# A change to a kernel

A Trainium2 kernel in raw Bass. Each change is traced through the code before it is run; then its result is given, and at the end why.

## The inputs

From the reference program:

~~~python
D_MODEL = 1024
BATCH = 1
SEQ = 512
DEPTH = 1
HG_HEADS = 4
HG_DIM = 128
HG_WIDTH = HG_HEADS * HG_DIM
HG_CHUNK = 64
AT_HEADS = 8
AT_KV_GROUPS = 2
AT_HEAD_DIM = 64
AT_WIDTH = AT_HEADS * AT_HEAD_DIM
AT_KV_WIDTH = AT_KV_GROUPS * AT_HEAD_DIM
Q_LORA = 256
IDX_HEADS = 8
IDX_DIM = 64
TOPK_MAX = 256
Q_BLOCK = 128
REL_BUCKETS = 32
REL_MAX_DIST = 128
D_FF = 4 * D_MODEL
EPS = 1e-6
IN_WIDTHS = (HG_WIDTH, HG_WIDTH, HG_WIDTH, HG_WIDTH,
             Q_LORA, AT_KV_WIDTH, AT_KV_WIDTH,
             IDX_DIM, IDX_HEADS,
             D_MODEL, D_MODEL)
IN_COLS = sum(IN_WIDTHS)
kernel_name = "hybrid_hgrn2_dsa_gated_block"
_drawn_inputs = setup_inputs
def setup_inputs(seed: int = 0) -> dict:
    key = jax.random.key(seed)
    ks = jax.random.split(key, 20)
    f32 = jnp.float32
    def w(k, shape, fan_in):
        return jax.random.normal(k, shape, f32) * (fan_in ** -0.5)
    def gain(k, shape):
        return 1.0 + 0.02 * jax.random.normal(k, shape, f32)
    return {
        "x": jax.random.normal(ks[0], (BATCH, SEQ, D_MODEL), f32),
        "attn_norm_g": gain(ks[1], (DEPTH, D_MODEL)),
        "w_in": w(ks[2], (DEPTH, D_MODEL, IN_COLS), D_MODEL),
        "hgrn_lb_logits": jax.random.normal(ks[3], (DEPTH + 1, HG_WIDTH), f32),
        "hgrn_norm_g": gain(ks[4], (DEPTH, HG_WIDTH)),
        "w_up_hgrn": w(ks[5], (DEPTH, HG_WIDTH, D_MODEL), HG_WIDTH),
        "q_norm_g": gain(ks[6], (DEPTH, Q_LORA)),
        "w_uq": w(ks[7], (DEPTH, Q_LORA, AT_WIDTH), Q_LORA),
        "w_iq": w(ks[8], (DEPTH, Q_LORA, IDX_HEADS * IDX_DIM), Q_LORA),
        "idx_k_norm_g": gain(ks[9], (DEPTH, IDX_DIM)),
        "idx_k_norm_b": 0.02 * jax.random.normal(ks[10], (DEPTH, IDX_DIM), f32),
        "rel_bias": 0.5 * jax.random.normal(ks[11], (REL_BUCKETS, AT_HEADS), f32),
        "w_up_attn": w(ks[12], (DEPTH, AT_WIDTH, D_MODEL), AT_WIDTH),
        "w_o": w(ks[13], (DEPTH, D_MODEL, D_MODEL), D_MODEL),
        "mlp_norm_g": gain(ks[14], (DEPTH, D_MODEL)),
        "w_mlp_in": w(ks[15], (DEPTH, D_MODEL, D_FF), D_MODEL),
        "w_mlp_out": w(ks[16], (DEPTH, D_FF, D_MODEL), D_FF),
        "final_norm_g": gain(ks[17], (D_MODEL,)),
    }
def setup_inputs(seed=0):
    import zlib
    import numpy as np
    out = dict(_drawn_inputs(seed))
    spreads = {}
    factors = {'hgrn_norm_g': 8.0,
     'q_norm_g': 6.429,
     'idx_k_norm_g': 6.682,
     'idx_k_norm_b': 7.197,
     'mlp_norm_g': 3.286,
     'final_norm_g': 2.863}
    for name, (base, spread) in spreads.items():
        noise = np.random.default_rng([zlib.crc32(name.encode()), seed]).standard_normal(out[name].shape)
        drawn = base * np.exp(spread * noise) if base else spread * noise
        out[name] = __import__('jax').numpy.asarray(drawn.astype(out[name].dtype))
    for name, factor in factors.items():
        out[name] = (out[name] * factor).astype(out[name].dtype)
    return out
~~~

## The kernel

This version passes the check below. Parts that the changes do not touch are left out, as marked.

~~~python
from contextlib import ExitStack
import numpy as np
import concourse.bass as bass
from concourse import mybir
F32 = mybir.dt.float32
F32R = mybir.dt.float32r
I32 = mybir.dt.int32
ALU = mybir.AluOpType
ACT = mybir.ActivationFunctionType
AX = mybir.AxisListType
P = 128
T = 512
D = 1024
NT = T // P
KD_ = D // P
HG = 4
HGW = HG * P
C = P
LEVELS = 7
AH, DH = 8, 64
GR = 2
QL = 256
IH = 8
TOPK = 128
BUCKETS = 32
F = 4 * D
EPS = 1e-6
NEG = -1.0e30
FILL = -3.0e38
TAKEN = -3.4e38
SLAB = 1024
SLOTS = 4
AHEAD = 3
PLAN = ([("hf", j) for j in range(4)] + [("hq", j) for j in range(4)] + [("c0", j) for j in range(4)]
# ... lines 35 to 37 left out
NPLAN = len(PLAN)
FB = 512
NFB = F // FB
PER_FB = 8
NSLAB = NPLAN + NFB * PER_FB
AT_SLAB = {k: n for n, k in reversed(list(enumerate(PLAN)))}
K_IDENT, K_MASK, K_RESET, K_CAUSAL = 0, P, P + LEVELS * 64, P + LEVELS * 64 + T
K_FLIP = K_CAUSAL + P
K_COLS = K_FLIP + P
V_ATTN, V_MLP, V_Q, V_HG, V_LB0, V_LB1, V_IKG, V_IKB = 0, 8, 16, 18, 22, 26, 30, 31
V_COLS = 32
PRODUCTS = (1, 7, 4, 5, 6, 3, 2)
WIN = 2 * P
TI = T - P
BT_LEN = P + WIN
def build(nc, x, slabs, vecs, consts, onehot, rel_bias, final_g, out):
    with ExitStack() as ctx:
        at = [0]
        base = 16512
        def place(name, off_kb, cols, dt=F32, rows=P):
            return nc.alloc_sbuf_tensor_at(name, [rows, cols], dt, offset=base + int(off_kb * 1024))
        def sem(name):
            return ctx.enter_context(nc.semaphore(name))
        raw = [place(f"raw{s}", 4 * s, SLAB) for s in range(SLOTS)]
        whi = [place(f"whi{s}", 16 + 4 * s, SLAB, F32R) for s in range(SLOTS)]
        wlo = [place(f"wlo{s}", 32 + 4 * s, SLAB, F32R) for s in range(SLOTS)]
# ... lines 64 to 109 left out
        thb = place("thb", 153, KD_ * T)
        mxh = place("mxh", 88, KD_ * T, F32R)
        mxl = place("mxl", 129, KD_ * T, F32R)
        y = place("y", 153, NT * D)
        ys = place("ys", 113, NT * D)
        hh = place("hh", 169, 4 * T, F32R)
        hl = place("hl", 177, 4 * T, F32R)
        rt = [place(f"rt{i}", 185 + 2 * i, T) for i in range(2)]
        hv = place("hv", 136, 4 * T)
        br = {"11": place("br11", 88, SLAB), "12": place("br12", 92, SLAB),
              "21": place("br21", 96, SLAB), "22": place("br22", 100, SLAB)}
        acc = {p: place(f"acc{p}", 104 + 4 * i, SLAB) for i, p in enumerate((1, 4, 5, 6, 3))}
        wt1, wt2 = place("wt1", 145, SLAB), place("wt2", 149, SLAB)
        wt4 = place("wt4", 203.5, SLAB)
        sa, sb, sx = place("sa", 189, T), place("sb", 191, T), place("sx", 197.5, T)
        ah = [place(f"ah{i}", 169 + 2 * i if i < 4 else 116 + 2 * i, T, F32R) for i in range(7)]
        al = [place(f"al{i}", 177 + 2 * i if i < 4 else 122 + 2 * i, T, F32R) for i in range(7)]
        fg = place("fg", 193, D)
        z = place("z", 185, 512)
        junk = place("junk", 203.5, T)
        wide = place("wide", 189, D)
        mskb = place("mskb", 205.5, LEVELS * 64)
        ssx, rsx = small[:, 250:255], small[:, 4:8]
        ssq, rsq = small[:, 8:12], small[:, 12:16]
        mv, rik = small[:, 16:24], small[:, 24:28]
        wix = small[:, 28:60]
        lb, oml = small[:, 60:64], small[:, 64:68]
        ghg = small[:, 68:72]
        sso, rso = small[:, 72:88], small[:, 88:104]
        nmx, esum = small[:, 104:136], small[:, 136:168]
        mx8 = small[:, 168:192]
        bst = small[:, 192:216]
        mhalf = small[:, 216:220]
        lbd = small[:, 220:224]
        resum = small[:, 224:226]
        ssy, rsy = small[:, 226:230], small[:, 230:234]
        ssf, rsf = small[:, 234:238], small[:, 238:242]
        ssg, r2y = small[:, 242:246], small[:, 246:250]
        ident = cst[:, K_IDENT:K_IDENT + P]
        reset = cst[:, K_RESET:K_RESET + T]
        causal = cst[:, K_CAUSAL:K_CAUSAL + P]
        bank = [ctx.enter_context(nc.psum_tensor(f"bank{b}", [P, 512], F32)) for b in range(8)]
        scratch = nc.dram_tensor("bias_rows", [AH, P, BT_LEN], F32).ap()
        raw_in = [sem(f"raw_in{s}") for s in range(SLOTS)]
        br_in = {k: sem(f"br_in{k}") for k in br}
        hi_done, lo_done, lop_done, slab_used = sem("hi_done"), sem("lo_done"), sem("lop_done"), sem("slab_used")
        full = [sem(f"full{b}") for b in range(8)]
        free = [sem(f"free{b}") for b in range(8)]
        const_in, fg_in, y_in, out_done = sem("const_in"), sem("fg_in"), sem("y_in"), sem("out_done")
        ident_in, vec_in = sem("ident_in"), sem("vec_in")
        x_in = [sem(f"x_in{t}") for t in range(NT)]
        names = ("sqd_done xna_done sq_done rs_done xn_done hTh_done cqn_done kd_done stat_done mv_done ikn_done wix_done "
                 "cqh_done acc_done causal_done max_done rep_done am_done lbd_done left_done mskb_done lbs_done lb_done ghg_done "
                 "f_done k_done ln_done scan_done th_done diff_done ex_done xm_done a_zero d0_done d1_done "
                 "e1_done qd_done kk_done ro_done on_done oah_done scr_done bt_in bm_done e_done "
                 "rsum_done pv_done ob_done obn_done obh_done mix_done mxh_done mxl_done hv_done hh_done hl_done fin_done rq_done "
                 "rik_done ry_done rf_done fe_done z_done act_fin pool_step acc_zero wt_done s_done ah_done al_done ymix_done mix_step iqh_done aqh_done kdh_done ikh_done ikl_done")
        S = {n: sem(n) for n in names.split()}
        SQ_X, SQ_CQ, SQ_HG, SQ_Y, SQ_F = 0, NT, 2 * NT, 2 * NT + 4 * HG, 3 * NT + 4 * HG
        side = {n: [] for n in range(NPLAN)}
        uses = [0] * 8
        def take(b):
            uses[b] += 1
            return b, uses[b] - 1
        tiles = {}
        for n, (kind, j) in enumerate(PLAN):
            if kind in ("c0", "hi", "hg") and j == 0 or kind == "wo" and j % 4 == 0:
                tiles[n] = [None] * NT
            elif kind in ("c0", "hi", "hg", "wo"):
                tiles[n] = n - 1 if isinstance(tiles[n - 1], list) else tiles[n - 1]
            elif kind == "c1":
                tiles[n] = "side"
            elif kind in ("hf", "hq", "ga", "gb"):
                tiles[n] = [None]
            elif kind in ("iq", "uq"):
                tiles[n] = [None] * 4
            else:
                tiles[n] = [None] * 2
        r = 0
        proj_use = [0] * 4
        for n in range(NPLAN):
            if isinstance(tiles[n], list):
                for q in range(len(tiles[n])):
                    b = r % 4
                    tiles[n][q] = (b, proj_use[b])
                    proj_use[b] += 1
                    r += 1
        for n in range(NPLAN):
            if isinstance(tiles[n], int):
                tiles[n] = tiles[tiles[n]]
        PRO = 1
        tiles = {n: v if v == "side" else [(b, u + PRO) for b, u in v] for n, v in tiles.items()}
        uses[4:8] = [PRO] * 4
        SIDEB = [4, 5, 6, 7]
        rot = [0]
        def nextb():
            b = SIDEB[rot[0] % 4]
            rot[0] += 1
            return take(b)
# ... lines 209 to 212 left out
        NU = len(units)
        idx_units = [(i, h) for i in (1, 2, 3) for h in range(IH)]
        rounds = TOPK // 8
        def spread(steps, first, last):
            span = last - first + 1
            for q, s in enumerate(steps):
                side[first + q * span // len(steps)].append(s)
        def file(n, *steps):
            side[n].extend(steps)
# ... lines 222 to 268 left out
        BK = {}
# ... lines 270 to 278 left out
                    BK[s] = (take(4 + u % 2) if u < NU else None, take(6) if 2 <= u <= NU + 1 else None,
                             pv_bank if u >= 3 else None)
                elif s[0] in need:
                    BK[s] = [nextb() for _ in range(need[s[0]])]
                elif s[0] == "top":
                    for i in s[1]:
                        top_at[i, s[2]] = n_top
                        n_top += 1
        N_TOP = n_top
        PARTS = 4
        PART_OF = {"turn": 1, "decay_k": 0, "exp_k": 3, "decay_q": 3, "use_k": 3, "use_q": 2}
        HI_PART = [0 if n < n_ua - 1 else 1 for n in range(NPLAN)]
        LO_PART = [0 if n < n_ua - 1 else 2 for n in range(NPLAN)]
        woven = {}
        for n in range(NPLAN):
            woven[n] = [[] for _ in range(PARTS)]
            count = sum(s in BK for s in side[n])
            tops = sum(s[0] == "top" for s in side[n])
            seen, p, top = 0, 0, 0
            for s in side[n]:
                if s in BK:
                    p = (2 * seen + 1) * PARTS // (2 * count)
                    seen += 1
                if s[0] in PART_OF:
                    woven[n][PART_OF[s[0]]].append(s)
                elif s[0] == "top":
                    woven[n][top * PARTS // tops].append(s)
                    top += 1
                else:
                    woven[n][p].append(s)
        mlp_bank = [(b, PRO + proj_use[b] if b < 4 else uses[b]) for b in range(8)]
        assert len({PRO + v for v in proj_use}) == 1
        MLP_K = [4, 0, 5, 6, 7, 1, 2, 3]
        MB = PRO + proj_use[0] + 1
        MB2 = [uses[4 + t] + 1 for t in range(NT)]
        by_count, seen = {}, 0
        for n, (kind, j) in enumerate(PLAN):
            if kind in ("c0", "hi", "hg", "wo") and j % 4 != 3:
                seen += 1
                by_count[n] = seen
        BY_COUNT = seen
        BY_POOL = range(n_uq + 1, n_ua + 1)
        NLO = NPLAN - len(BY_POOL)
        def split_done(n):
            if n in BY_POOL:
                return lop_done, n - BY_POOL[0] + 1
            return lo_done, n + 1 - sum(m in BY_POOL for m in range(n))
        def used_up(n):
            if n in by_count:
                return slab_used, by_count[n]
            b, u = c1_bank if tiles[n] == "side" else tiles[n][-1]
            return full[b], u + 1
        NST = NFB - 1
        WPB = 4 + len(PRODUCTS)
        PBANKS = ((0, 1), (4, 5), (2, 3), (0, 1), (2, 3), (0, 1), (6, 7))
        KEPT = (1, 6)
        USE_B = [4, 4, 3, 3]
        def in_use(m, it):
            return it * USE_B[m] + MB
        def out_use(p, q, it):
            b = PBANKS[p][q]
            return it * USE_B[b] + (MB + {0: 1, 3: 2, 5: 3, 2: 1, 4: 2}[p])
        def product_full(p, q, it):
            b = PBANKS[p][q]
            return full[b], it + (MB2[b - 4] + 1) if p in KEPT else out_use(p, q, it) + 1
        def loop_blocks(eng, body, last):
            with eng.Fori(0, NST, 1) as it:
                body(it)
            last(NST)
        def W_of(i):
            return (i + 1) * P
        SC_OFF = [0, 128, 384, 768]
        def sc_of(i):
            return sc[:, SC_OFF[i]:SC_OFF[i] + W_of(i)]
        def rows_hi(h):
            return slice(64 * (h % 2), 64 * (h % 2) + 64)
        def rows_lo(h):
            return slice(64 - 64 * (h % 2), 128 - 64 * (h % 2))
        def slab_view(t, s, kt):
            return t[s][:, :].rearrange("p (k c) -> p k c", k=kt)
        hTh3 = hTh[:, :].rearrange("p (k t) -> p k t", k=KD_)
        hTl3 = hTl[:, :].rearrange("p (k t) -> p k t", k=KD_)
        cqh3 = cqh[:, :].rearrange("p (k t) -> p k t", k=2)
        cql3 = cql[:, :].rearrange("p (k t) -> p k t", k=2)
        oah3 = oah[:, :].rearrange("p (k t) -> p k t", k=HG)
        oal3 = oal[:, :].rearrange("p (k t) -> p k t", k=HG)
        obh3 = obh[:, :].rearrange("p (k t) -> p k t", k=4)
        obl3 = obl[:, :].rearrange("p (k t) -> p k t", k=4)
        mxh3 = mxh[:, :].rearrange("p (k t) -> p k t", k=KD_)
        mxl3 = mxl[:, :].rearrange("p (k t) -> p k t", k=KD_)
        hv3 = hv[:, :].rearrange("p (k t) -> p k t", k=4)
        def a_part(r, c):
            return hv3[:, 2 * c:2 * c + 2, 256 * r:256 * r + 256]
        def two(t):
            return t[:, :].rearrange("p (k t) -> p k t", k=2)
# ... lines 374 to 407 left out
        def _(sp):
# ... lines 409 to 412 left out
            def load(n):
                s = n % SLOTS
                if n >= SLOTS:
                    sp.wait_ge(*split_done(n - SLOTS))
                sp.dma_start(raw[s][:, :], slabs[n]).then_inc(raw_in[s], 16)
            def mlp_slab(m, it):
                return slabs[bass.ds(it * PER_FB + (NPLAN + m), 1), :, :].rearrange("a p c -> (a p) c")
            def load_out(it):
                for k, m, after in (("11", 4, WPB - 3), ("12", 6, WPB - 5), ("22", 7, WPB - 1), ("21", 5, WPB)):
                    sp.wait_ge(lo_done, it * WPB + (NLO - WPB + after))
                    sp.dma_start(br[k][:, :], mlp_slab(m, it)).then_inc(br_in[k], 16)
            for n in range(SLOTS):
# ... lines 425 to 436 left out
            with sp.Fori(0, NST, 1) as it:
                load_out(it)
                for m in range(4):
                    sp.wait_ge(lo_done, it * WPB + (NLO + m + 1))
                    sp.dma_start(raw[(NPLAN + m) % SLOTS][:, :], mlp_slab(m, it + 1)
                                 ).then_inc(raw_in[(NPLAN + m) % SLOTS], 16)
# ... lines 443 to 452 left out
        def _(pool):
            pg = [0]
            def chain(ins):
                pg[0] += 1
                ins.then_inc(S["pool_step"], 1)
                pool.wait_ge(S["pool_step"], pg[0])
            def rsqrt_mean(dst, src, n, width):
                chain(pool.tensor_scalar(dst, src, 1.0 / width, EPS, ALU.mult, ALU.add))
                return pool.tensor_tensor(dst, dst, mhalf[:, 0:n], ALU.pow)
            chain(pool.memset(mhalf, -0.5))
            pool.memset(hA[:, :], 0.0).then_inc(S["a_zero"], 1)
            for t in range(NT):
                pool.wait_ge(S["sq_done"], SQ_X + t + 1)
                ss = ssx[:, t:t + 1]
                if t < NT - 1:
                    chain(pool.tensor_scalar(ss, ss, 1.0, EPS, ALU.mult, ALU.add))
                else:
                    pool.wait_ge(S["sqd_done"], 1)
                    chain(pool.tensor_tensor(ss, ss, ssx[:, NT:NT + 1], ALU.add))
                pool.tensor_tensor(rsx[:, t:t + 1], ss, mhalf[:, 0:1], ALU.pow).then_inc(S["rs_done"], 1)
            chain(pool.memset(mskb[:, :], 1.0))
            for l in range(LEVELS):
                B, H = 2 << l, 1 << l
# ... lines 476 to 480 left out
            def do_side(s):
                if s[0] == "prep":
                    pool.wait_ge(S["sq_done"], SQ_CQ + NT)
                    rsqrt_mean(rsq, ssq, NT, QL).then_inc(S["rq_done"], 1)
                    for g in range(GR):
                        src = c03[:, :, QL + DH * g:QL + DH * g + DH].unsqueeze(2).to_broadcast([P, NT, 2, DH])
                        pool.tensor_copy(kd5[:, :, g], src).then_inc(S["kd_done"], 1)
                    pool.wait_ge(S["mv_done"], NT)
                    mv3 = mv.rearrange("p (t c) -> p t c", c=2)
                    rsqrt_mean(rik, mv3[:, :, 1], NT, 1).then_inc(S["rik_done"], 1)
                if s[0] == "index":
                    _, u, i, h = s
                    if h == IH - 1:
                        pool.wait_ge(S["acc_done"], u + 1)
                        q = sc_of(i)[:, i * P:(i + 1) * P]
                        pool.affine_select(out=q, in_=q, compare_op=ALU.is_ge, fill=FILL, base=0,
                                           pattern=[[-1, P]], channel_multiplier=1).then_inc(S["causal_done"], 1)
                if s[0] == "diff":
                    l = s[1]
                    B, H = 2 << l, 1 << l
                    pool.wait_ge(S["scan_done"], HG)
                    if l >= 2:
                        b, u = BK["mul", l - 2][1]
                        pool.wait_ge(full[b], u + 1)
                    f = hF[:, :].rearrange("p (n b) -> p n b", b=B)
                    xx = hX[l % 2][:, :].rearrange("p (n b) -> p n b", b=B)
                    mid = f[:, :, H - 1:H].to_broadcast([P, HG * T // B, H])
                    pool.tensor_tensor(xx[:, :, 0:H], mid, f[:, :, 0:H], ALU.subtract).then_inc(S["left_done"], 1)
                if s[0] == "out":
                    c = s[1]
                    pool.wait_ge(S["sq_done"], SQ_HG + HG * (c + 1))
                    rsqrt_mean(rso[:, 4 * c:4 * c + 4], sso[:, 4 * c:4 * c + 4], 4, P).then_inc(S["ro_done"], 1)
                if s[0] == "attn" and s[1] < NU:
                    u = s[1]
                    i, h = units[u]
                    if u == 0:
                        pool.wait_ge(S["bt_in"], 16)
                        b, n_ = BK["out", NT - 1][0]
                        pool.wait_ge(full[b], n_ + 1)
                    if h == 0:
                        pool.wait_ge(S["am_done"], i + 1)
                    if u >= 2:
                        b, n_ = BK["attn", u - 2][0]
                        pool.wait_ge(free[b], n_ + 1)
                    w = W_of(i)
                    far = max(w - WIN, 0)
                    if far:
                        pool.tensor_scalar(bm[u % 2][:, 0:far], sc_of(i)[:, 0:far], bt3[:, h, 0:1], None, ALU.add)
                    pool.tensor_tensor(bm[u % 2][:, far:w], bt3[:, h, WIN - (w - far):WIN], sc_of(i)[:, far:w],
                                       ALU.add).then_inc(S["bm_done"], 1)
            for n in range(NPLAN):
                if n + AHEAD in BY_POOL:
                    q = (n + AHEAD) % SLOTS
                    pool.wait_ge(hi_done, n + AHEAD + 1)
                    pool.tensor_tensor(wlo[q][:, :], raw[q][:, :], whi[q][:, :].bitcast(F32),
                                       ALU.subtract).then_inc(lop_done, 1)
                for s in side[n]:
                    do_side(s)
            b, u = tiles[n_ub + 3][-1]
            pool.wait_ge(full[b], u + 1)
            for p in acc:
                pool.memset(acc[p][:, :], 0.0).then_inc(S["acc_zero"], 1)
            pool.wait_ge(S["sq_done"], SQ_Y + NT)
            chain(rsqrt_mean(rsy, ssy, NT, D))
            pool.tensor_tensor(r2y, rsy, rsy, ALU.mult).then_inc(S["ry_done"], 1)
            for t in range(NT):
                pool.wait_ge(S["sq_done"], SQ_F + t + 1)
                c = slice(t, t + 1)
                pool.tensor_scalar(ssf[:, c], ssf[:, c], 1.0, EPS, ALU.mult, ALU.add).then_inc(S["fe_done"], 1)
            for t in range(NT):
                pool.wait_ge(S["fe_done"], t + 1)
                pool.wait_ge(S["sq_done"], SQ_F + NT + t + 1)
                c = slice(t, t + 1)
                chain(pool.tensor_tensor(ssg[:, c], ssg[:, c], ssf[:, c], ALU.add))
                pool.tensor_tensor(rsf[:, c], ssg[:, c], mhalf[:, 0:1], ALU.pow).then_inc(S["rf_done"], 1)
        @block.scalar
        def _(act):
            def hi(n):
                s = n % SLOTS
                act.wait_ge(raw_in[s], 16 * (n // SLOTS + 1))
                if n >= SLOTS:
                    act.wait_ge(*used_up(n - SLOTS))
                act.copy(whi[s][:, :], raw[s][:, :]).then_inc(hi_done, 1)
            def wait_full(bu):
                act.wait_ge(full[bu[0]], bu[1] + 1)
            squares = [0]
            def square(src, width, acc, scale=1.0):
                if squares[0]:
                    act.wait_ge(S["sq_done"], squares[0])
                squares[0] += 1
                act.activation((wide if width > T else junk)[:, 0:width], src, ACT.Square, scale=scale, accum_out=acc).then_inc(S["sq_done"], 1)
            for t in range(NT):
                act.wait_ge(x_in[t], 16)
                w = D if t < NT - 1 else D // 2
                square(xs3[:, t, 0:w], w, ssx[:, t:t + 1], D ** -0.5)
            act.wait_ge(S["rs_done"], NT)
            act.wait_ge(S["sqd_done"], 1)
            act.activation(xs3[:, NT - 1, D // 2:D], xs3[:, NT - 1, D // 2:D], ACT.Copy,
                           scale=rsx[:, NT - 1:NT]).then_inc(S["xna_done"], 1)
            hi(0)
            act.wait_ge(vec_in, 16)
            for k in range(KD_):
                act.wait_ge(full[k], 1)
                act.activation(hTh3[:, k, :], bank[k][:, :], ACT.Copy,
                               scale=vec[:, V_ATTN + k:V_ATTN + k + 1]).then_inc(S["hTh_done"], 1)
            hi(1)
            act.wait_ge(S["lbd_done"], 1)
            act.activation(lb, lbd, ACT.Sigmoid).then_inc(S["lbs_done"], 1)
            hi(2)
            def copy_out(dst, bu, signal, **kw):
                wait_full(bu)
                act.activation(dst, bank[bu[0]][:, :], kw.pop("func", ACT.Copy), **kw).then_inc(S[signal], 1)
            def evict(n, p):
                kind, j = PLAN[n]
                last = p == PARTS - 1
                if kind == "c0" and j == 3:
                    b, u = tiles[n][p]
                    wait_full((b, u))
                    act.activation(c03[:, p, :], bank[b][:, :], ACT.Copy).then_inc(free[b], 1)
                    act.wait_ge(free[b], u + 1)
                    square(c03[:, p, 0:QL], QL, ssq[:, p:p + 1])
                if kind == "c1" and last:
                    b, u = c1_bank
                    wait_full(c1_bank)
                    act.activation(ikT[:, :], bank[b][0:DH + IH, :], ACT.Copy).then_inc(free[b], 1)
                if kind == "hf" and last:
                    b, u = tiles[n][0]
                    wait_full((b, u))
                    act.activation(hF[:, j * T:(j + 1) * T], bank[b][:, :], ACT.Sigmoid).then_inc(free[b], 1)
                if kind in ("iq", "uq"):
# ... lines 611 to 616 left out
                    for h in (2 * p, 2 * p + 1):
                        act.activation(dst[h][rows_hi(h), :], bank[b][rows_hi(h), 0:w], ACT.Copy,
                                       scale=scale).then_inc(S[signal], 1)
                if kind == "hq" and last:
                    b, u = tiles[n][0]
                    wait_full((b, u))
                    slot = (j + 2) % HG
                    act.activation(hQ[:, slot * T:(slot + 1) * T], bank[b][:, :], ACT.Copy).then_inc(free[b], 1)
                if kind == "hi" and j == 3:
                    b, u = tiles[n][p]
                    wait_full((b, u))
                    act.activation(hV3[:, p, :], bank[b][:, :], ACT.Copy).then_inc(free[b], 1)
                if kind == "hg" and j == 3:
                    b, u = tiles[n][p]
                    if p == 0:
                        act.wait_ge(S["kk_done"], 1)
                    wait_full((b, u))
                    act.activation(hSG3[:, p, :], bank[b][:, :], ACT.Tanh, scale=0.5).then_inc(S["th_done"], 1)
                if kind == "ga" and last:
                    b, u = tiles[n][0]
                    wait_full((b, u))
                    if j == 0:
                        act.wait_ge(S["acc_done"], len(idx_units))
                        act.wait_ge(S["scr_done"], 16)
                    act.activation(tha3[:, j, :], bank[b][:, :], ACT.Tanh, scale=0.5).then_inc(free[b], 1)
                if kind == "gb" and last:
                    b, u = tiles[n][0]
                    wait_full((b, u))
                    act.activation(thb3[:, j, :], bank[b][:, :], ACT.Tanh, scale=0.5).then_inc(free[b], 1)
                if kind == "ub" and last:
                    for q, (b, u) in enumerate(tiles[n]):
                        m = 2 * j + q
                        act.wait_ge(S["mix_done"], m + 1)
                        act.activation(mxh3[:, m, :], tha3[:, m, :], ACT.Copy).then_inc(S["mxh_done"], 1)
                    if j == 3:
                        act.dma_start(y3[:, :, :], x.rearrange("b (t p) d -> p (b t) d", p=P)).then_inc(y_in, 16)
            def do_side(s):
                k = s[0]
                if k == "ikT":
                    b, u = BK[s][0]
                    wait_full((b, u))
                    act.activation(iks[:, :], bank[b][:, 0:NT * (DH + IH)], ACT.Copy).then_inc(free[b], 1)
                if k == "cqT":
                    for q in range(2):
                        copy_out(cqh3[:, q, :], BK[s][q], "cqh_done", scale=vec[:, V_Q + q:V_Q + q + 1])
                if k == "kdT":
                    for g in range(GR):
                        b, u = BK[s][g]
                        wait_full((b, u))
                        act.activation(kdh3[:, g, :], bank[b][:, :], ACT.Copy).then_inc(S["kdh_done"], 1)
                if k == "iknT":
                    b, u = BK[s][0]
                    act.wait_ge(S["scr_done"], 16)
                    act.wait_ge(free[b], u + 1)
                    act.activation(ikh[:, :], ikd[:, :], ACT.Copy).then_inc(S["ikh_done"], 1)
                if k == "index":
                    _, u, i, h = s
# ... lines 674 to 677 left out
                    act.activation(rel[u % 2][:, 0:W_of(i)], bank[b][:, 0:W_of(i)], ACT.Relu,
                                   scale=DH ** -0.5).then_inc(free[b], 1)
                if k == "rows_out":
                    b, u = BK["bias_rows",][0]
# ... lines 682 to 699 left out
                if k == "turn":
                    for q, bu in enumerate(BK[s]):
                        wait_full(bu)
                        act.activation(hA[:, (8 + 4 * q) * C:(12 + 4 * q) * C], bank[bu[0]][:, :],
                                       ACT.Copy).then_inc(free[bu[0]], 1)
                if k == "kT":
                    c = s[1]
                    bk = BK[s][0]
                    wait_full(bk)
                    if c:
                        wait_full(BK["state", c - 1][0])
                    act.activation(hKT[:, :], bank[bk[0]][:, :], ACT.Copy).then_inc(free[bk[0]], 1)
                if k == "out":
                    c = s[1]
                    bo = BK[s][0]
                    wait_full(bo)
                    if c == 0:
                        act.wait_ge(S["d0_done"], 1)
                        act.wait_ge(S["d1_done"], 1)
                    act.activation(hO3[:, c, :], bank[bo[0]][:, :], ACT.Copy).then_inc(free[bo[0]], 1)
                if k == "bt":
                    wait_full(BK["out", NT - 1][0])
# ... lines 722 to 730 left out
                if k == "attn":
                    u = s[1]
                    bq, btp, bv = BK[s]
                    if btp is not None:
# ... lines 735 to 739 left out
                        act.activation(et[v % 2][:, 0:W_of(i)], bank[6][:, 0:W_of(i)],
                                       ACT.Copy).then_inc(free[6], 1)
                    if u < NU:
                        i, h = units[u]
# ... lines 744 to 747 left out
                    if bv is not None and units[u - 3][1] == AH - 1:
# ... lines 749 to 753 left out
                        act.activation(ob3[:, i, :], bank[7][:, :],
                                       ACT.Copy).then_inc(S["ob_done"] if i < NT - 1 else free[7], 1)
                if k == "obT":
                    for q in range(4):
                        copy_out(obh3[:, q, :], BK[s][q], "obh_done")
            def out_squares(c):
                b, u = BK["out", c][0]
                act.wait_ge(free[b], u + 1)
                for h in range(HG):
                    q = HG * c + h
                    square(hO3[:, c, h * P:(h + 1) * P], P, sso[:, q:q + 1])
# ... lines 765 to 780 left out
            def hi_in(m, it):
                s = (NPLAN + m) % SLOTS
                act.wait_ge(raw_in[s], it * 16 + 16 * ((NPLAN + m) // SLOTS + 1))
                act.copy(whi[s][:, :], raw[s][:, :]).then_inc(hi_done, 1)
            def hi_out(k, it):
                s = (NPLAN + 4 + k) % SLOTS
                act.copy(whi[s][:, :], w_src[k][:, :]).then_inc(hi_done, 1)
            def relu(m, it):
                act.wait_ge(full[m], in_use(m, it) + 1)
                act.activation(rt[m % 2][:, :], bank[m][:, :], ACT.Relu).then_inc(free[m], 1)
                act.wait_ge(free[m], in_use(m, it) + 1)
                act.activation(hv3[:, m, :], rt[m % 2][:, :], ACT.Square).then_inc(S["hv_done"], 1)
            def a_hi(k, it, signal, val):
                act.wait_ge(S[signal], it * 4 + val)
                act.activation(two(ah[k]), a_src[k], ACT.Copy).then_inc(S["ah_done"], 1)
            def block_(it):
                act.wait_ge(full[7], it + MB2[3])
# ... lines 798 to 828 left out
            def last_(it):
                for m in range(4):
                    if m == 0:
                        hi_in(3, it)
                    else:
# ... lines 834 to 836 left out
                        s = (NPLAN + 4 + k) % SLOTS
                        act.copy(whi[s][:, :], w_last[k][:, :]).then_inc(hi_done, 1)
                    relu(m, it)
                    act.wait_ge(S["hv_done"], it * 4 + (m + 1))
                    act.activation(hh3[:, m, :], hv3[:, m, :], ACT.Copy).then_inc(S["hh_done"], 1)
                act.wait_ge(br_in[w_last_in[3]], it * 16 + 16)
                s = (NPLAN + 7) % SLOTS
                act.copy(whi[s][:, :], w_last[3][:, :]).then_inc(hi_done, 1)
            loop_blocks(act, block_, last_)
            for t in range(NT):
# ... lines 847 to 852 left out
            act.wait_ge(S["z_done"], 1)
            act.activation(ys3[:, NT - 1, 0:512], z[:, :], ACT.Copy, scale=rsf[:, NT - 1:NT]).then_inc(S["act_fin"], 1)
        @block.vector
        def _(dve):
            def lo(n):
                s = n % SLOTS
                dve.wait_ge(hi_done, n + 1)
                dve.tensor_tensor(wlo[s][:, :], raw[s][:, :], whi[s][:, :].bitcast(F32),
                                  ALU.subtract).then_inc(lo_done, 1)
            def wait_full(bu):
                dve.wait_ge(full[bu[0]], bu[1] + 1)
            for t in range(NT):
                if t == NT - 1:
                    dve.wait_ge(x_in[t], 16)
                    h_ = xs3[:, t, D // 2:D]
                    dve.tensor_tensor_reduce(rt[0][:, :], h_, h_, 1.0 / D, EPS, ALU.mult, ALU.add,
                                             ssx[:, NT:NT + 1]).then_inc(S["sqd_done"], 1)
                dve.wait_ge(S["rs_done"], t + 1)
                w = D if t < NT - 1 else D // 2
                dve.tensor_scalar(xs3[:, t, 0:w], xs3[:, t, 0:w], rsx[:, t:t + 1], None,
                                  ALU.mult).then_inc(S["xn_done"], 1)
            lo(0)
            dve.wait_ge(vec_in, 16)
            def lo_scaled(dst, bu, scale, hi_ap, hi_sem, val):
                dve.wait_ge(S[hi_sem], val)
                dve.scalar_tensor_tensor(out=dst, in0=bank[bu[0]][:, :], scalar=scale, in1=hi_ap.bitcast(F32),
                                         op0=ALU.mult, op1=ALU.subtract).then_inc(free[bu[0]], 1)
            for k in range(KD_):
                lo_scaled(hTl3[:, k, :], (k, 0), vec[:, V_ATTN + k:V_ATTN + k + 1], hTh3[:, k, :], "hTh_done", k + 1)
            dve.tensor_tensor(lbd, vec[:, V_LB0:V_LB0 + 4], vec[:, V_LB1:V_LB1 + 4],
                              ALU.subtract).then_inc(S["lbd_done"], 1)
            dve.tensor_scalar(ghg, vec[:, V_HG:V_HG + 4], 0.5, None, ALU.mult).then_inc(S["ghg_done"], 1)
            lo(1)
            dve.wait_ge(S["lbs_done"], 1)
            dve.tensor_scalar(oml, lb, -1.0, 1.0, ALU.mult, ALU.add).then_inc(S["lb_done"], 1)
            lo(2)
            def evict(n, p):
                kind, j = PLAN[n]
                last = p == PARTS - 1
                if kind == "hf" and last:
# ... lines 893 to 895 left out
                    dve.wait_ge(S["lb_done"], 1)
                    dve.tensor_scalar(f, f, oml[:, j:j + 1], lb[:, j:j + 1], ALU.mult, ALU.add).then_inc(S["f_done"], 1)
                    dve.wait_ge(S["f_done"], j + 1)
                    dve.tensor_scalar(k, f, -1.0, 1.0, ALU.mult, ALU.add).then_inc(S["k_done"], 1)
                if kind in ("iq", "uq"):
                    dst, w, scale, hi_sem = ((iqs_h, TI, 1.0, "iqh_done") if kind == "iq" else
# ... lines 902 to 909 left out
                if kind == "hg" and j == 3:
                    b, u = tiles[n][p]
                    dve.wait_ge(S["th_done"], p + 1)
                    dve.scalar_tensor_tensor(out=hSG3[:, p, :], in0=hSG3[:, p, :], scalar=1.0, in1=bank[b][:, :],
                                             op0=ALU.add, op1=ALU.mult).then_inc(free[b], 1)
                if kind == "ua" and p % 2:
                    q = p // 2
# ... lines 917 to 921 left out
                    dve.scalar_tensor_tensor(out=tha3[:, m, :], in0=tha3[:, m, :], scalar=1.0, in1=bank[b][:, :],
                                             op0=ALU.add, op1=ALU.mult).then_inc(free[b], 1)
                if kind == "ub" and p % 2:
                    q = p // 2
# ... lines 926 to 930 left out
                    dve.scalar_tensor_tensor(out=thb3[:, m, :], in0=thb3[:, m, :], scalar=1.0, in1=bank[b][:, :],
                                             op0=ALU.add, op1=ALU.mult).then_inc(free[b], 1)
                if kind == "ub" and last:
                    for q, (b, u) in enumerate(tiles[n]):
                        m = 2 * j + q
                        dve.wait_ge(free[b], u + 1)
                        dve.tensor_tensor(tha3[:, m, :], tha3[:, m, :], thb3[:, m, :], ALU.add).then_inc(S["mix_done"], 1)
                    for q in range(2):
                        m = 2 * j + q
                        dve.wait_ge(S["mxh_done"], m + 1)
                        dve.tensor_tensor(mxl3[:, m, :], tha3[:, m, :], mxh3[:, m, :].bitcast(F32),
                                          ALU.subtract).then_inc(S["mxl_done"], 1)
                if kind == "wo" and j % 4 == 3:
                    half = j // 4
# ... lines 945 to 949 left out
                    dve.scalar_tensor_tensor(out=yy, in0=bank[b][:, :], scalar=0.5, in1=yy,
                                             op0=ALU.mult, op1=ALU.add).then_inc(free[b], 1)
            def do_side(s):
                k = s[0]
# ... lines 954 to 957 left out
                if k == "prep":
                    dve.wait_ge(S["rq_done"], 1)
                    for t in range(NT):
                        q = c03[:, t, 0:QL]
                        dve.tensor_scalar(q, q, rsq[:, t:t + 1], None, ALU.mult).then_inc(S["cqn_done"], 1)
                    b, u = BK["ikT",][0]
                    dve.wait_ge(free[b], u + 1)
                    dve.tensor_scalar(wix.rearrange("p (t h) -> p t h", t=NT), iks3[:, :, DH:DH + IH],
                                      IH ** -0.5, None, ALU.mult).then_inc(S["wix_done"], 1)
                    for t in range(NT):
                        dve.bn_stats(bst[:, 6 * t:6 * t + 6], iks3[:, t, 0:DH]).then_inc(S["stat_done"], 1)
                    for t in range(NT):
                        dve.wait_ge(S["stat_done"], t + 1)
                        dve.bn_aggr(mv[:, 2 * t:2 * t + 2], bst[:, 6 * t:6 * t + 6]).then_inc(S["mv_done"], 1)
                    dve.wait_ge(S["rik_done"], 1)
                    for t in range(NT):
                        dve.tensor_scalar(ikn4[:, t], iks3[:, t, 0:DH].unsqueeze(1).to_broadcast([P, 2, DH]),
                                          mv[:, 2 * t:2 * t + 1], rik[:, t:t + 1], ALU.subtract,
                                          ALU.mult).then_inc(S["ikn_done"], 1)
                if k == "cqT":
                    for q in range(2):
                        lo_scaled(cql3[:, q, :], BK[s][q], vec[:, V_Q + q:V_Q + q + 1], cqh3[:, q, :], "cqh_done", q + 1)
                if k == "kdT":
                    for g in range(GR):
                        b, u = BK[s][g]
                        dve.wait_ge(S["kdh_done"], g + 1)
                        dve.tensor_tensor(kdl3[:, g, :], bank[b][:, :], kdh3[:, g, :].bitcast(F32),
                                          ALU.subtract).then_inc(free[b], 1)
                if k == "iknT":
                    b, u = BK[s][0]
                    wait_full((b, u))
                    dve.tensor_scalar(ikd[:, :], bank[b][:, :], vec[:, V_IKG:V_IKG + 1], vec[:, V_IKB:V_IKB + 1],
                                      ALU.mult, ALU.add).then_inc(free[b], 1)
                    dve.wait_ge(S["ikh_done"], 1)
                    dve.tensor_tensor(ikl[:, :], ikd[:, :], ikh[:, :].bitcast(F32), ALU.subtract).then_inc(S["ikl_done"], 1)
                if k == "index":
                    _, u, i, h = s
# ... lines 995 to 1000 left out
                    else:
                        dve.wait_ge(S["acc_done"], u)
                        dve.scalar_tensor_tensor(out=sc_of(i), in0=r_, scalar=w, in1=sc_of(i), op0=ALU.mult,
                                                 op1=ALU.add).then_inc(S["acc_done"], 1)
                if k == "top":
                    _, tiles_, r_ = s
# ... lines 1007 to 1023 left out
                if k == "log":
# ... lines 1025 to 1027 left out
                    f = hF[:, j * T:(j + 1) * T]
                    dve.tensor_tensor_scan(f, reset, f, 0.0, ALU.mult, ALU.add).then_inc(S["scan_done"], 1)
                if k == "diff":
                    l = s[1]
                    B, H = 2 << l, 1 << l
# ... lines 1033 to 1039 left out
                    for to, of in ((slice(z, 2 * z), slice(0, z)), (slice(0, z), slice(z, 2 * z))):
                        dve.tensor_tensor(xx[:, to, H:B], f[:, of, H:B], mid[:, of, :],
                                          ALU.subtract).then_inc(S["diff_done"], 1)
                if k == "xm":
                    l = s[1]
                    B, H = 2 << l, 1 << l
# ... lines 1046 to 1055 left out
                if k == "put":
                    l = s[1]
                    B, H = 2 << l, 1 << l
# ... lines 1059 to 1085 left out
                if k == "decay_k":
                    wait_full(BK["mul", LEVELS - 2][1])
                    dve.tensor_tensor(hX[1][:, :].rearrange("p (u t) -> p u t", t=C),
                                      hf_u[:, :, C - 1:C].to_broadcast([P, 16, C]), hf_u[:, :, :],
                                      ALU.subtract).then_inc(S["d1_done"], 1)
                if k == "use_k":
                    wait_full(BK["diag", HG - 1][0])
# ... lines 1093 to 1129 left out
                if k == "attn":
                    u = s[1]
                    bq, btp, bv = BK[s]
                    if u < NU:
# ... lines 1134 to 1139 left out
                        dve.tensor_tensor_reduce(tt[u % 3][:, 0:w], bank[bq[0]][:, 0:w], bm[u % 2][:, 0:w], -1.0,
                                                 3.4e38, ALU.add, ALU.min, nmx[:, u:u + 1]).then_inc(free[bq[0]], 1)
                    if bv is not None and units[u - 3][1] == AH - 1:
                        i = units[u - 3][0]
# ... lines 1144 to 1174 left out
            def final(t):
                c = slice(t, t + 1)
                if t == NT - 1:
                    dve.tensor_tensor(z[:, :], y3[:, t, 0:512], fg[:, 0:512], ALU.mult).then_inc(S["z_done"], 1)
                dve.wait_ge(S["rf_done"], t + 1)
                o = slice(512, D) if t == NT - 1 else slice(0, D)
                dve.scalar_tensor_tensor(out=ys3[:, t, o], in0=y3[:, t, o], scalar=rsf[:, c], in1=fg[:, o],
                                         op0=ALU.mult, op1=ALU.mult).then_inc(S["fin_done"], 1)
            def lo_op(q, src, it):
                s = (NPLAN + q) % SLOTS
                dve.wait_ge(hi_done, it * WPB + (NPLAN + q + 1))
                dve.tensor_tensor(wlo[s][:, :], src[:, :], whi[s][:, :].bitcast(F32), ALU.subtract).then_inc(lo_done, 1)
            def lo_in(m, it):
                lo_op(m, raw[(NPLAN + m) % SLOTS], it)
            def lo_out(k, it):
                lo_op(4 + k, w_src[k], it)
            def w_sum(out_, a_, b_, after, it):
                if after:
                    dve.wait_ge(S["wt_done"], it * 4 + after)
                dve.tensor_tensor(out_[:, :], a_[:, :], b_[:, :], ALU.subtract).then_inc(S["wt_done"], 1)
            def arrived(k, it):
                dve.wait_ge(br_in[k], it * 16 + 16)
            def s_sum(out_, a_, b_, op, it, hv_count=0, after=0):
                if hv_count:
                    dve.wait_ge(S["hv_done"], it * 4 + hv_count)
                if after:
                    dve.wait_ge(S["s_done"], it * 4 + after)
                dve.tensor_tensor(two(out_), a_, b_, op).then_inc(S["s_done"], 1)
            def a_lo(k, it):
                dve.wait_ge(S["ah_done"], it * 7 + (k + 1))
                dve.tensor_tensor(two(al[k]), a_src[k], two(ah[k]).bitcast(F32), ALU.subtract).then_inc(S["al_done"], 1)
            def gather(p, it):
                for q in range(2):
                    b = PBANKS[p][q]
                    dve.wait_ge(*product_full(p, q, it))
                    a_ = acc[PRODUCTS[p]][:, q * T:(q + 1) * T]
                    dve.tensor_tensor(a_, bank[b][:, :], a_, ALU.add).then_inc(free[b], 1)
# ... lines 1212 to 1248 left out
            def add_y(t, half, src):
                yy = y3[:, t, half * 512:(half + 1) * 512]
                return dve.scalar_tensor_tensor(out=yy, in0=src, scalar=r2y[:, t:t + 1], in1=yy, op0=ALU.mult, op1=ALU.add)
            def last_(it):
                def w_lo(k):
                    lo_op(4 + k, w_last[k], it)
                def h_lo(m):
                    dve.wait_ge(S["hh_done"], m + 1)
                    dve.tensor_tensor(hl3[:, m, :], hv3[:, m, :], hh3[:, m, :].bitcast(F32),
                                      ALU.subtract).then_inc(S["hl_done"], 1)
                def mix(out_, a_, b_, op, after):
                    if after:
                        dve.wait_ge(S["mix_step"], after)
                    dve.tensor_tensor(out_[:, :], a_[:, :], b_[:, :], op).then_inc(S["mix_step"], 1)
# ... lines 1263 to 1314 left out
        def _(pe):
            def wait_free(bu):
                if bu[1]:
                    pe.wait_ge(free[bu[0]], bu[1])
            def three(dst, lh, ll, rh, rl, start, stop):
                pe.matmul(dst, lh, rh, start=start, stop=False)
                pe.matmul(dst, lh, rl, start=False, stop=False)
                return pe.matmul(dst, ll, rh, start=False, stop=stop)
            def transposes(dst_bu, srcs):
                wait_free(dst_bu)
                for q, src in enumerate(srcs):
                    last = pe.transpose(bank[dst_bu[0]][:, q * P:(q + 1) * P], src, ident)
                last.then_inc(full[dst_bu[0]], 1)
# ... lines 1328 to 1403 left out
            def do_side(s):
# ... lines 1405 to 1441 left out
                if k == "mul":
                    l = s[1]
                    B, H = 2 << l, 1 << l
# ... lines 1445 to 1565 left out
            def hidden(m, it):
                s = (NPLAN + m) % SLOTS
                wh, wl = slab_view(whi, s, KD_), slab_view(wlo, s, KD_)
                pe.wait_ge(lo_done, it * WPB + (NLO + m + 1))
                pe.wait_ge(free[m], in_use(m, it))
                for q, k in enumerate(MLP_K):
                    if m == 0:
                        pe.wait_ge(free[k], mlp_bank[k][1] + 1)
                    ins = three(bank[m][:, :], wh[:, k, :], wl[:, k, :], hTh3[:, k, :], hTl3[:, k, :],
                                q == 0, q == KD_ - 1)
                ins.then_inc(full[m], 1)
# ... lines 1577 to 1652 left out
def kernel(x, attn_norm_g, w_in, hgrn_lb_logits, hgrn_norm_g, w_up_hgrn, q_norm_g, w_uq, w_iq, idx_k_norm_g,
# ... lines 1654 to 1656 left out
    A = np.ascontiguousarray
    def slab(w):
        k, c = w.shape[0] // P, w.shape[1]
        s = np.asarray(w).reshape(k, P, c).transpose(1, 0, 2).reshape(P, k * c)
        return s if k * c == SLAB else np.pad(s, ((0, 0), (0, SLAB - k * c)))
# ... lines 1662 to 1688 left out
    def cols(v):
        return np.asarray(v).reshape(-1, P).T
# ... lines 1691 to 1698 left out
    args = [nc.dram_tensor(n, a.shape, mybir.dt.from_np(a.dtype), kind="ExternalInput").ap() for n, a in arrays.items()]
    out = nc.dram_tensor("out", (1, T, D), F32, kind="ExternalOutput").ap()
# ... lines 1701 to 1704 left out
~~~

## The check

Each version is built for the chip and then run in the instruction-level simulator with its race detector on. The run must end, and the outputs must be finite and agree with the reference within bounds. A version can fail by a data race, a semaphore race, a deadlock, NaN or inf, wrong values, a read of memory that it has not written, or a refusal by the build. The simulator fills memory that was never written with NaN and refuses most reads of bytes that still belong to an earlier tile.

## Change 1, to the kernel above

~~~diff
--- before.py
+++ after.py
@@ -532,8 +532,7 @@
                 if n + AHEAD in BY_POOL:
                     q = (n + AHEAD) % SLOTS
                     pool.wait_ge(hi_done, n + AHEAD + 1)
-                    pool.tensor_tensor(wlo[q][:, :], raw[q][:, :], whi[q][:, :].bitcast(F32),
-                                       ALU.subtract).then_inc(lop_done, 1)
+                    pool.dma_start(raw[q][:, :], whi[q][:, :].bitcast(F32), accum_op=ALU.add).then_inc(lop_done, 16)
                 for s in side[n]:
                     do_side(s)
             b, u = tiles[n_ub + 3][-1]
~~~

### Trace

1. The diff has one hunk, in the pool engine's loop over `n in range(NPLAN)`. The instruction `pool.tensor_tensor(wlo[q], raw[q], whi[q].bitcast(F32), ALU.subtract).then_inc(lop_done, 1)` becomes `pool.dma_start(raw[q][:, :], whi[q][:, :].bitcast(F32), accum_op=ALU.add).then_inc(lop_done, 16)`. Buffers touched are `raw[q]` (now written), `whi[q]` (read) and `wlo[q]` (no longer written). The semaphore is `lop_done`, whose step goes from 1 to 16.

2. Legality of the operands. Both sides are `[128, 1024]` F32 in SBUF after the bitcast, 4 KiB per partition. The Trainium skill's DMA page allows accumulate only on a DMA issued from GpSimd, and this one is issued from `pool`. Source and destination dtypes are both float32, so no cast is involved. Each name covers 1024 contiguous elements of a partition, so no destination element is named twice. An increment of 16 is a legal DMA step. The instruction appears buildable.

3. Who wrote `wlo[q]` for these slabs? `BY_POOL = range(n_uq + 1, n_ua + 1)` holds the slabs whose low part the pool makes. `split_done(n)` returns `lop_done, n - BY_POOL[0] + 1` for them, and `lo_done` for the rest, with the BY_POOL ones subtracted from the count. The vector engine's `lo(n)` therefore has no increment counted for a BY_POOL slab. The removed line was the writer of `wlo[q]` for such a slab. After the change, `wlo[q]` keeps the low part of slab n-4 in the same slot, or an older one.

4. Does the new DMA produce the same difference elsewhere? It adds `whi` to `raw`, giving raw + whi in `raw[q]`, about twice the weight. The matmul helper `three(dst, lh, ll, rh, rl, ...)` takes the low operand from `wlo` in the printed `hidden`; the projections' bodies (`token_part`, `feature_part`, `mms`) are left out. No printed line redirects BY_POOL slabs to `raw`. Even if one did, 2w instead of w - whi would be wrong. Either way the value is wrong, provided the run gets that far.

5. Semaphore values. The first BY_POOL slab, m0 = BY_POOL[0], is waited on as `lop_done >= 1`; the second as `>= 2`; the k-th as `>= k`. With the DMA, the first transfer raises the count to 16 through increments by its engines. The skill states that only the full 16 means all data has landed, and that engines finish independently. So `lop_done >= 1` can pass after one engine's share.

6. Which printed waiter follows with a conflicting access? `load(n)`: `sp.wait_ge(*split_done(n - SLOTS))`, then `sp.dma_start(raw[s][:, :], slabs[n])`. For n = m0 + 4 the wait is `lop_done >= 1`, and the load writes `raw[s]`, the same slot that the accumulating DMA is reading and writing. Is any other wait on the sync queue closing this? The printed load holds only that wait. With the threshold at 1 of 16, the remaining shares of the accumulate are not ordered before the load. That is two writes to `raw[q]` without order.

7. Later slabs: the second waits for `>= 2`, already met by the first DMA alone. Then `load(m0 + 5)` may write `raw` before or during the second accumulate, which has not necessarily been issued. The pool issues it after `hi_done >= m0 + 2` and its side work for the previous n. The load needs nothing of that. The last BY_POOL slab, K-th, waits for `>= K`; for K up to 16 the first DMA covers every threshold. So the order is lost for each of them, more widely than in step 6.

8. Does a similar gap reach `whi`? `hi(n)` waits for `raw_in[s]` and `used_up(n - SLOTS)`, which rests on matmul completion. The tensor engine's matmul wait is in left-out lines, but its wait through `split_done` would also use threshold k. The matmuls could finish and `hi(m0 + 4)` overwrite `whi[q]` while the DMA source is still being read. This is a second unordered pair, resting partly on unprinted lines.

9. Is a wait that different increments can meet the better name? The threshold 2 can be met by either the first DMA's sixteen units or the second's, and two DMAs share `lop_done` in flight. That is a semaphore ambiguity too, but the memory pair in step 6 arises already with the first DMA. A hang does not follow: the values reached exceed every threshold.

10. Weighing. Wrong values are possible if the run reaches the comparison, since `wlo` is stale. The race detector acts earlier: the weakened wait leaves `raw[q]` written by the accumulate and by the next load with nothing between. The expected first failure is that data race, with a semaphore report or wrong values as the alternatives.

Verdict before the run: it fails with a data race (chance of passing: 2 in 100).

### Result

The version failed with a semaphore race.

~~~text
SemaphoreRace: SP (I-224) waits for semaphore $110 lop_done >= 1, which can be met part-way through Pool (I-495) (incremented it to 16): on hardware the wait may pass before all of it has landed.
~~~

## Trying a fix

Step 5 found this fault: SP (I-224) waits through split_done for $110 lop_done >= 1, while Pool (I-495), the accumulating DMA, raises it to 16. A repair must also cure steps 3 and 4: the missing wlo and the wrong sign.

~~~diff
--- before.py
+++ after.py
@@ -158,4 +158,5 @@
         const_in, fg_in, y_in, out_done = sem("const_in"), sem("fg_in"), sem("y_in"), sem("out_done")
         ident_in, vec_in = sem("ident_in"), sem("vec_in")
+        lacc_done = sem("lacc_done")
         x_in = [sem(f"x_in{t}") for t in range(NT)]
         names = ("sqd_done xna_done sq_done rs_done xn_done hTh_done cqn_done kd_done stat_done mv_done ikn_done wix_done "
@@ -533,5 +534,8 @@
                     q = (n + AHEAD) % SLOTS
                     pool.wait_ge(hi_done, n + AHEAD + 1)
-                    pool.dma_start(raw[q][:, :], whi[q][:, :].bitcast(F32), accum_op=ALU.add).then_inc(lop_done, 16)
+                    chain(pool.tensor_scalar(wlo[q][:, :], whi[q][:, :].bitcast(F32), -1.0, None, ALU.mult))
+                    pool.dma_start(raw[q][:, :], wlo[q][:, :].bitcast(F32), accum_op=ALU.add).then_inc(lacc_done, 16)
+                    pool.wait_ge(lacc_done, 16 * (n + AHEAD - BY_POOL[0] + 1))
+                    pool.tensor_copy(wlo[q][:, :], raw[q][:, :]).then_inc(lop_done, 1)
                 for s in side[n]:
                     do_side(s)
~~~

The DMA completes on its own semaphore in full steps of 16, and lop_done again rises by 1 per slab, after the copy. The DMA adds -whi to raw, and the copy rounds that difference into wlo as F32R, as the removed subtraction did. The old hi_done wait still guards both buffers. Remaining risks are one more semaphore, the simulator's handling of an accumulating SBUF DMA, and left-out lines that may use raw; they look small. Chance of passing: 87 in 100.

The patched version passed the check.

The pass shows that the patched order and values hold in the simulator; it was not run on a chip. The patch cures the fault: `lop_done` keeps its thresholds and rises by 1 only after a copy that follows the DMA's full count. The pool queue now waits for each DMA before its side work, and the patch adds two pool compute instructions per slab of `BY_POOL`. No run tested the repair of the sign and of `wlo` alone.

## Why change 1 failed

The deciding rule is in the Trainium skill's DMA page: a DMA's increments come separately from its engines, and only the full 16 means that all data has landed. Before the change, a compute instruction made one increment on completion, so each threshold counted whole instructions.

The fault is real on a chip too (not run): the next load may overwrite `raw[s]` while other DMA engines still read and write it for the accumulate.

The trace in hindsight. Steps 5 and 6 had the cause: "`lop_done >= 1` can pass after one engine's share". Step 9 went wrong. It put the semaphore fault at "threshold 2" and at two DMAs sharing `lop_done`, then preferred the memory pair because that pair "arises already with the first DMA". The semaphore fault arises there too. The check lists a semaphore race as a failure of its own, and the printed `then_inc(lop_done, 16)` beside `n - BY_POOL[0] + 1` showed one. Step 10 assumed that the memory pair would be reported first, with no line for it.

Step 8 leaned partly on the tensor engine's unprinted wait, as it said, so its second pair is plausible but not shown by the printed lines. The wrong-value fault of steps 3 and 4 was masked by the earlier stop, so no run shows it. The patched version lacks it: the pool writes `-whi` into `wlo`, the DMA adds that to `raw`, and the copy puts the difference into `wlo`.

To carry over. When a compute instruction that increments by 1 is replaced by a DMA that increments by 16, recompute every threshold on that semaphore and check that no wait can be met by increments of a DMA that it does not mean to count while one that it does is unfinished. A threshold inside the 16 is itself a semaphore race, to be weighed before the memory conflict it permits.
